# A change to a kernel

A Trainium2 kernel in Tile. Each change is traced through the code before it is run; then its result is given, and at the end why.

## The inputs

From the reference program:

~~~python
D_MODEL = 2048
BATCH = 1
SEQ = 256
DEPTH = 2
CHUNK = 64
Q_BLOCK = 128
D_MIX = D_MODEL
D_ATT = D_MIX // 2
D_SSM = D_MIX - D_ATT
N_HEADS = 8
HEAD_DV = D_ATT // N_HEADS
HEAD_DK = HEAD_DV // 2
SSM_GROUP = 16
N_GROUPS = D_SSM // SSM_GROUP
STATE = 64
N_BUCKETS = 32
MAX_DISTANCE = 128
EPS = 1e-6
NEG_INF = -1e30
D_IN = 4 * D_ATT + 2 * D_SSM
kernel_name = "hybrid_diffattn_s5_parallel_heads"
_drawn_inputs = setup_inputs
def setup_inputs(seed: int = 0) -> dict:
    key = jax.random.key(seed)
    ks = jax.random.split(key, 20)
    f32 = jnp.float32
    nrm = lambda k, shape, s: jax.random.normal(k, shape, f32) * s
    x = jax.random.normal(ks[0], (BATCH, SEQ, D_MODEL), f32)
    rel_bias = nrm(ks[1], (N_BUCKETS, N_HEADS), 0.1)
    pre_norm_g = 1.0 + nrm(ks[2], (DEPTH, D_MODEL), 0.02)
    post_norm_g = 1.0 + nrm(ks[3], (DEPTH, D_MODEL), 0.02)
    w_in = nrm(ks[4], (DEPTH, D_MODEL, D_IN), D_MODEL ** -0.5)
    lambda_q1 = nrm(ks[5], (DEPTH, HEAD_DK), 0.1)
    lambda_k1 = nrm(ks[6], (DEPTH, HEAD_DK), 0.1)
    lambda_q2 = nrm(ks[7], (DEPTH, HEAD_DK), 0.1)
    lambda_k2 = nrm(ks[8], (DEPTH, HEAD_DK), 0.1)
    subln_g = 1.0 + nrm(ks[9], (DEPTH, HEAD_DV), 0.02)
    ssm_a_re = -0.5 + nrm(ks[10], (DEPTH, N_GROUPS, STATE), 0.01)
    ssm_a_im = (math.pi * jnp.arange(STATE, dtype=f32))[None, None, :] + nrm(ks[11], (DEPTH, N_GROUPS, STATE), 0.01)
    ssm_log_dt = jax.random.uniform(ks[12], (DEPTH, N_GROUPS), f32, math.log(1e-3), math.log(1e-1))
    ssm_b_re = nrm(ks[13], (DEPTH, N_GROUPS, STATE, SSM_GROUP), (2 * SSM_GROUP) ** -0.5)
    ssm_b_im = nrm(ks[14], (DEPTH, N_GROUPS, STATE, SSM_GROUP), (2 * SSM_GROUP) ** -0.5)
    ssm_c_re = nrm(ks[15], (DEPTH, N_GROUPS, SSM_GROUP, STATE), (2 * STATE) ** -0.5)
    ssm_c_im = nrm(ks[16], (DEPTH, N_GROUPS, SSM_GROUP, STATE), (2 * STATE) ** -0.5)
    ssm_d = nrm(ks[17], (DEPTH, D_SSM), 1.0)
    w_glu = nrm(ks[18], (DEPTH, D_SSM, 2 * D_SSM), D_SSM ** -0.5)
    w_out = nrm(ks[19], (DEPTH, D_MIX, D_MODEL), D_MIX ** -0.5)
    return {"x": x, "rel_bias": rel_bias, "pre_norm_g": pre_norm_g, "post_norm_g": post_norm_g,
            "w_in": w_in, "lambda_q1": lambda_q1, "lambda_k1": lambda_k1,
            "lambda_q2": lambda_q2, "lambda_k2": lambda_k2, "subln_g": subln_g,
            "ssm_a_re": ssm_a_re, "ssm_a_im": ssm_a_im, "ssm_log_dt": ssm_log_dt,
            "ssm_b_re": ssm_b_re, "ssm_b_im": ssm_b_im, "ssm_c_re": ssm_c_re,
            "ssm_c_im": ssm_c_im, "ssm_d": ssm_d, "w_glu": w_glu, "w_out": w_out}
def setup_inputs(seed=0):
    import zlib
    import numpy as np
    out = dict(_drawn_inputs(seed))
    spreads = {}
    factors = {'subln_g': 2.802,
     'ssm_a_re': 8.0,
     'ssm_b_re': 3.039,
     'ssm_b_im': 3.097,
     'ssm_c_re': 3.063,
     'ssm_c_im': 3.01}
    for name, (base, spread) in spreads.items():
        noise = np.random.default_rng([zlib.crc32(name.encode()), seed]).standard_normal(out[name].shape)
        drawn = base * np.exp(spread * noise) if base else spread * noise
        out[name] = __import__('jax').numpy.asarray(drawn.astype(out[name].dtype))
    for name, factor in factors.items():
        out[name] = (out[name] * factor).astype(out[name].dtype)
    return out
~~~

## The kernel

This version passes the check below. Parts that the changes do not touch are left out, as marked.

~~~python
import math
from collections import deque
from contextlib import ExitStack
import concourse.bass as bass
import concourse.tile as tile
from concourse import mybir
from concourse._compat import with_exitstack
from concourse.masks import make_identity
F32 = mybir.dt.float32
F32R = mybir.dt.float32r
I32 = mybir.dt.int32
AF = mybir.ActivationFunctionType
ALU = mybir.AluOpType
AX = mybir.AxisListType
DEPTH = 2
D = 2048
HEADS = 8
NPAIR = 32
EPS = 1e-6
NK = 3.0 / 16.0
DK = math.sqrt(D)
NEG = -1e30
MAGIC = 12582912.0
SC = 70
Y0 = (81, 80)
GB = 2
W1 = 1
W2 = 6
PG = 1
CAP = 1500.0
RES = 0.0
SA = 51
SD = 2
SB = (75, 65)
SE = (2, 2)
PB = (80, 79)
PD = (1, 1)
F0 = 7
EB = 400
W3 = 4
WB = 1
LT = 6
LB = 2
SX = 144
NA = 2
TPS = ([(0, 1024), (1024, 1024)], [(0, 512), (512, 768), (1280, 768)])
WY = 2
UB = 1500
YS = (3, 3)
GELU_C = math.sqrt(2.0 / math.pi)
BUCKET_STARTS = [0, 1, 2, 3, 4, 5, 6, 7, 8, 12, 16, 23, 32, 46, 64, 91]
COL = {"q": 0, "k": 1024, "v": 2048, "za": 3072, "u": 4096, "zs": 5120}
@with_exitstack
def hybrid_trunk(ctx: ExitStack, tc, x, rel_bias, pre_norm_g, post_norm_g, w_in, lambda_q1, lambda_k1,
                 lambda_q2, lambda_k2, subln_g, ssm_a_re, ssm_a_im, ssm_log_dt, ssm_b_re, ssm_b_im,
                 ssm_c_re, ssm_c_im, ssm_d, w_glu, w_out, onehot, out):
    nc = tc.nc
    V, A, P, G, SY = nc.vector, nc.scalar, nc.tensor, nc.gpsimd, nc.sync
    cp = ctx.enter_context(tc.tile_pool(name="cp", bufs=1))
    rp = ctx.enter_context(tc.tile_pool(name="rp", bufs=1))
    wp = ctx.enter_context(tc.tile_pool(name="wp", bufs=5))
    sp = ctx.enter_context(tc.tile_pool(name="sp", bufs=3))
    tp = ctx.enter_context(tc.tile_pool(name="tp", bufs=3))
    t5 = ctx.enter_context(tc.tile_pool(name="t5", bufs=2))
    ty = ctx.enter_context(tc.tile_pool(name="ty", bufs=1))
    scp = ctx.enter_context(tc.tile_pool(name="sc", bufs=1))
    st = ctx.enter_context(tc.tile_pool(name="st", bufs=2))
    pa = ctx.enter_context(tc.tile_pool(name="pa", bufs=4, space=bass.MemoryType.PSUM))
    pb = ctx.enter_context(tc.tile_pool(name="pb", bufs=4, space=bass.MemoryType.PSUM))
    dp = ctx.enter_context(tc.tile_pool(name="dp", bufs=1, space=bass.MemoryType.DRAM))
    def R(i, name, dt=F32):
        return rp.tile([128, 2048], dt, tag=f"r{i}", name=name)
    def R56(name, dt=F32):
        return rp.tile([128, 4096], dt, tag="r56", name=name)
    def side(name):
        return pb.tile([128, 512], F32, tag="side", name=name)
    def acc(name):
        return pa.tile([128, 512], F32, tag="acc", name=name)
    def tmp(name):
        return tp.tile([128, 256], F32, tag="tmp", name=name)
    def tmp5(name):
        return t5.tile([128, 512], F32, tag="tmp5", name=name)
    load = [0.0]
    pload = [0.0]
    def tpose(o, i, idn):
        P.transpose(o, i, idn)
        pload[0] += 0.85 * i.shape[0]
    def cost(o):
        n = 1
        for d in o.shape[1:]:
            n *= d
        load[0] += 68 + n / 0.96
        return 68 + n / 0.96
    def mm4(o, l, r, start, stop):
        n, m = r.shape[-1], l.shape[-1]
        pload[0] += max(4 * n, 512) / 2.4 / (128 // max(m, 32)) * (1.0 if m > 64 else 1.7)
        mm(o, l, r, start, stop)
    def mm(o, l, r, start, stop):
        P.matmul(o, lhsT=l, rhs=r, start=start, stop=stop, skip_group_check=True)
    def joined(a, scale=1.0):
        s = tmp("join")
        act(s, a[:, 256:512], AF.Copy, scale=scale)
        stt(s, a[:, 0:256], scale, s, ALU.mult, ALU.add)
        return s
    def pmul(o, a, b):
        G.tensor_tensor(o, a, b, op=ALU.mult)
    def tt(o, a, b, op):
        V.tensor_tensor(o, a, b, op=op)
        return cost(o)
    def mul(o, a, b):
        return tt(o, a, b, ALU.mult)
    def stt(o, a, s, b, op0, op1):
        V.scalar_tensor_tensor(out=o, in0=a, scalar=s, in1=b, op0=op0, op1=op1)
        return cost(o)
    def ts(o, a, s1, s2, op0, op1=None):
        if op1 is None:
            V.tensor_scalar(o, a, s1, None, op0=op0)
        else:
            V.tensor_scalar(o, a, s1, s2, op0=op0, op1=op1)
        return cost(o)
    def act(o, i, f, **kw):
        A.activation(out=o, in_=i, func=f, **kw)
    ident = cp.tile([128, 128], F32, name="ident")
    ones = cp.tile([128, 128], F32, name="ones")
    eye16 = cp.tile([128, 16], F32, name="eye16")
    bias = cp.tile([128, HEADS, 256], F32, name="bias")
    prm = cp.tile([128, 50], F32, name="prm")
    apow = cp.tile([128, 2, 64, 4], F32, name="apow")
    a4s = cp.tile([128, 2, 64], F32, name="a4s")
    cf = cp.tile([128, 2, 64], F32, name="cf")
    nlam = cp.tile([128, 2], F32, name="nlam")
    rbc = cp.tile([128, 256], F32, name="rbc")
    rst = cp.tile([128, 2, 2], F32, name="rst")
    ssx = cp.tile([128, 2, 5], F32, name="ssx")
    sso = cp.tile([128, 2, 5], F32, name="sso")
    t0t = cp.tile([128, 8, 112], F32, name="t0t")
    t0 = cp.tile([128, 2, 4, 4, 32], F32, name="t0")
    tabs = dp.tile([128, 3072], F32, name="tabs")
    tab = dp.tile([8, 384], F32, name="tab")
    uds = dp.tile([128, 2048], F32, name="uds")
    xsave = dp.tile([256, D], F32, name="xsave")
    pre_g = [prm[:, 16 * l:16 * l + 16] for l in range(2)]
    dsk = [prm[:, 32 + 8 * l:40 + 8 * l] for l in range(2)]
    subg = [prm[:, 48 + l:49 + l] for l in range(2)]
    w_in_v = [w_in[l].rearrange("(k p) c -> p k c", p=128) for l in range(2)]
    w_glu_v = [w_glu[l].rearrange("(k p) c -> p k c", p=128) for l in range(2)]
    w_out_v = [w_out[l].rearrange("(k p) c -> p k c", p=128) for l in range(2)]
    chunks = []
    for l in range(DEPTH):
        chunks += [(l, "U4", n) for n in range(4)] + [(l, "u", b) for b in range(4, 8)]
        for seg in ("q", "k"):
            chunks += [(l, seg, b) for b in range(8)]
        for n in range(2):
            for seg in ("v", "za"):
                chunks += [(l, seg, 4 * n + j) for j in range(4)]
        for seg, n in (("zs", 8), ("glu", 8), ("out", 16)):
            chunks += [(l, seg, b) for b in range(n)]
    NCH = len(chunks)
    LAYER = NCH // DEPTH
    raw = {}
    split = {}
    def emit_dma(hs):
        if hs >= 2 * NCH:
            return
        l, seg, b = chunks[hs // 2]
        h = hs % 2
        t = wp.tile([128, 1024], F32, tag="raw", name="raw")
        raw[hs] = t
        if seg in ("u", "q", "k", "zs"):
            c0 = COL[seg] + 128 * b
            src = w_in_v[l][:, 8 * h:8 * h + 8, c0:c0 + 128]
        elif seg == "glu":
            c0 = 1024 * (1 - h) + 128 * b
            src = w_glu_v[l][:, :, c0:c0 + 128]
        elif seg == "U4":
            src = w_in_v[l][:, 4 * b + 2 * h:4 * b + 2 * h + 2, COL["u"]:COL["u"] + 512]
        elif seg == "out":
            k0, c0 = 4 * (b % 4) + 2 * h, 512 * (b // 4)
            src = w_out_v[l][:, k0:k0 + 2, c0:c0 + 512]
        else:
            k0, c0 = 4 * (b % 4) + 2 * h, COL[seg] + 512 * (b // 4)
            src = w_in_v[l][:, k0:k0 + 2, c0:c0 + 512]
        tv = t.rearrange("p (k c) -> p k c", k=src.shape[1])
        if hs == 0:
            for kk in range(2):
                SY.dma_start(out=tv[:, kk], in_=src[:, kk])
        else:
            SY.dma_start(out=tv, in_=src)
    weave = deque()
    late = {}
    urgent = deque()
    def fill(budget, force=False):
        while (budget > 0 and weave) or (urgent and (force or budget > 0)):
            if urgent:
# ... lines 195 to 204 left out
    def emit_hi(hs, halves=False):
# ... lines 206 to 214 left out
        elif hs == 2 * LAYER - LB:
            hold = rp.tile([128, 2048], F32R, tag="U", name="hold")
            hi = hold[:, 0:1024]
            late[hs] = hold[:, 1024:2048]
        else:
            hi = sp.tile([128, 1024], F32R, tag="hi", name="hi")
        for p in range(1 + halves):
            c = slice(512 * p, 512 * p + 512) if halves else slice(0, 1024)
            act(hi[:, c], raw[hs][:, c], AF.Copy)
        split[hs] = (hi, None)
    def emit_lo(hs, budget, halves=False):
# ... lines 226 to 228 left out
        lo = late[hs] if hs in late else sp.tile([128, 1024], F32R, tag="lo", name="lo")
        hf = hi.bitcast(F32)
        if (weave and budget > 0) or urgent:
            budget = UB if urgent else budget
            fill(budget / 3)
            for p in range(2):
                c = slice(512 * p, 512 * p + 512)
                tt(lo[:, c], src[:, c], hf[:, c], ALU.subtract)
                fill(budget / 3)
        elif halves:
            for p in range(2):
                c = slice(512 * p, 512 * p + 512)
                tt(lo[:, c], src[:, c], hf[:, c], ALU.subtract)
        else:
            tt(lo, src, hf, ALU.subtract)
        split[hs] = (hi, lo)
    def newton_ops(o, v, n, i=0):
        y = st.tile([128, n], F32, tag=f"nwy{n}{i}", name="nwy")
        h = st.tile([128, n], F32, tag=f"nwh{n}{i}", name="nwh")
        yield ts(y.bitcast(I32), v.bitcast(I32), -0.5, float(0x5F380000), ALU.mult, ALU.add)
        yield mul(h, y, y)
        yield mul(h, h, v)
        yield stt(h, h, -10.0 / 3.0, h, ALU.add, ALU.mult)
        yield ts(v, v, 9.0 / 64.0, None, ALU.mult)
        yield stt(y, h, 5.0, y, ALU.add, ALU.mult)
        yield mul(h, y, y)
        yield mul(h, h, v)
        yield stt(o, h, -3.0, y, ALU.add, ALU.mult)
    def newton(o, v, n):
        for _ in newton_ops(o, v, n):
            pass
    S = {}
    gens = []
    starts = {}
    def at(hs, g):
        starts.setdefault(hs, []).append(g)
    waiting = {}
    def advance(g):
        waiting.pop(g, None)
        try:
            r = next(g)
            if r:
                waiting[g] = r
        except StopIteration:
            gens.remove(g)
    def run_first(hs):
        gens.extend(starts.pop(hs, []))
        for g in list(gens):
            if g not in waiting:
                advance(g)
    def run_second():
        room = 4
        again = True
        while again:
            again = False
            for g in list(gens):
                if waiting.get(g, 9) <= room:
                    room -= waiting[g]
                    advance(g)
                    again = True
    def until(key):
        while key not in S:
            yield
# ... lines 292 to 295 left out
        G.dma_start(out=pt[0:64, 128:256], in_=ssm_a_re.rearrange("l (m g) p -> (l m) (g p)", g=2))
        G.dma_start(out=pt[64:128, 128:256], in_=ssm_a_im.rearrange("l (m g) p -> (l m) (g p)", g=2))
        G.dma_start(out=pt[0:64, 256:258], in_=ssm_log_dt.rearrange("l (m g) -> (l m) g", g=2))
        G.dma_start(out=bt[0:32, 0:384], in_=onehot)
        G.dma_start(out=bt[0:32, 384:392], in_=rel_bias)
        G.dma_start(out=bt[0:16, 1408:1536], in_=ssm_d.rearrange("l (k p) -> (l k) p", p=128))
        G.dma_start(out=bt[16:18, 1408:1536], in_=subln_g)
# ... lines 303 to 306 left out
    def params_gen():
# ... lines 308 to 312 left out
        yield 2
        ps = side("psp")
        tpose(ps[:, 0:128], pt[:, 128:256], ident)
        tpose(ps[:, 128:192], pt[0:64, 384:512], ident[0:64, 0:64])
        mm4(ps[0:8, 192:512], bt[0:32, 384:392], bt[0:32, 0:320], True, True)
        ps2 = side("psp2")
        mm4(ps2[0:8, 0:64], bt[0:32, 384:392], bt[0:32, 320:384], True, True)
        tpose(ps2[:, 64:82], bt[0:18, 1408:1536], ident[0:18, 0:18])
        w = pt[:, 512:].rearrange("p (a c) -> p a c", c=64)
        names = {}
        def T(nm):
            names.setdefault(nm, len(names))
            return w[:, names[nm]]
        act(T("ar"), ps[:, 0:64], AF.Copy)
        act(T("ai"), ps[:, 64:128], AF.Copy)
        act(T("ld"), ps[:, 128:192], AF.Copy)
        act(bt[0:8, 1024:1344], ps[0:8, 192:512], AF.Copy)
        act(bt[0:8, 1344:1408], ps2[0:8, 0:64], AF.Copy)
        act(prm[:, 32:50], ps2[:, 64:82], AF.Copy)
        weave.append(params_ops(T, bt))
        SY.dma_start(out=tab, in_=bt[0:8, 1024:1408])
# ... lines 334 to 341 left out
    def both(*gs):
        gs = list(gs)
        while gs:
            for g in list(gs):
                try:
                    yield next(g)
                except StopIteration:
                    gs.remove(g)
# ... lines 350 to 395 left out
        def cf_ops():
            yield ts(T("nr"), pr[0], 1.0, None, ALU.subtract)
            yield mul(T("den"), T("ar"), T("ar"))
            yield mul(T("d2"), T("ai"), T("ai"))
            yield tt(T("den"), T("den"), T("d2"), ALU.add)
            V.reciprocal(out=T("den"), in_=T("den"))
            yield cost(T("den"))
            for o, p, q, op in ((0, T("nr"), pi[0], ALU.add), (1, pi[0], T("nr"), ALU.subtract)):
                yield mul(T("d2"), p, T("ar"))
                yield mul(T("d3"), q, T("ai"))
                yield tt(T("d2"), T("d2"), T("d3"), op)
                yield mul(cf[:, o], T("d2"), T("den"))
        def pow_ops():
            for e, s, o in ((1, 0, 0), (2, 1, 0), (3, 1, 1)):
                yield mul(T("p2"), pr[s], pr[o])
                yield mul(T("p3"), pi[s], pi[o])
                yield tt(pr[e], T("p2"), T("p3"), ALU.subtract)
                yield mul(T("p2"), pr[s], pi[o])
                yield mul(T("p3"), pi[s], pr[o])
                yield tt(pi[e], T("p2"), T("p3"), ALU.add)
# ... lines 416 to 430 left out
    def prep_gen(l, slots, w_first):
        K = f"{l}"
# ... lines 433 to 449 left out
        for a in range(2):
            for hb in range(2):
                yield 1
                ps = side("psc")
                for j in range(4):
                    tpose(ps[:, 128 * j:128 * j + 128], cv[:, a, 4 * hb + j], ident)
                yield
                psv = ps.rearrange("p (m g c) -> p m g c", g=2, c=16)
                for d in range(2):
                    rows = slice(64 * d, 64 * d + 64)
                    act(cmv[rows, 16 * hb:16 * hb + 16, a, 16 * d:16 * d + 16], psv[rows, :, d], AF.Copy,
                        scale=1.0 if a == 0 else -1.0)
                    act(ccv[rows, a, 16 * hb:16 * hb + 16], psv[rows, :, d], AF.Copy)
        yield from until("pw")
        while l and not S["zfree"]:
            yield
        if l == 0:
            zb = rp.tile([128, 4096], F32, tag="big", name="zb")
# ... lines 468 to 473 left out
        if not w_first:
            weave.append(g_ops(l, ccv, tcn, gslots))
        yield from until("z" + K)
        yield 1
        ps = side("pst")
        zv = [z.rearrange("p (a m q) -> p a m q", a=2, m=16) for z in zt]
        for b in range(8):
            for a in range(2):
                for q in range(4):
                    m = 4 * b + q
                    mm4(ps[32 * q:32 * q + 32, 64 * b:64 * b + 64], cmv[:, m, a], zv[m // 16][:, a, m % 16],
                       a == 0, a == 1)
        yield
        act(t0t[:, :, 0:64], ps.rearrange("p (b q) -> p b q", b=8), AF.Copy)
        yield
        dd = tcn[:, 896:1024].rearrange("p (b c) -> p b c", b=8)
# ... lines 490 to 492 left out
        if not w_first:
            yield from until("g" + K)
        wi = []
        while l and not S["wfree"]:
            yield
        for b in range(8):
            if b % 4 == 0:
                wi.append(R(wslots[b // 4], "wi"))
            yield 1
            ps = side("psw")
            for pp in range(2):
                m = 4 * b + 2 * pp
# ... lines 505 to 507 left out
            yield
            psv = ps.rearrange("p (h a g q) -> p h a g q", h=2, a=2, g=2)
            wv = wi[b // 4].rearrange("p (b h r a q) -> p b h r a q", b=4, h=2, r=2, a=2)[:, b % 4]
            for r in range(2):
                for g in range(2):
                    act(wv[64 * g:64 * g + 64, :, r], psv[64 * r:64 * r + 64, :, :, g], AF.Copy)
            if l and b == WB - 1:
                for _ in range(WY):
# ... lines 516 to 520 left out
    def z_ops(l, bv, zt, tcn):
        cfl = [cf[:, a, 32 * l:32 * l + 32] for a in range(2)]
        apl = [apow[:, a, 32 * l:32 * l + 32, :] for a in range(2)]
        for hf in range(2):
            zv = zt[hf].rearrange("p (a m e c) -> p a m e c", a=2, m=16, e=4)
            zl = zv[:, :, :, 3]
            ms = slice(16 * hf, 16 * hf + 16)
            br, bi = bv[:, 0, ms], bv[:, 1, ms]
            cr = cfl[0][:, ms].unsqueeze(2).to_broadcast([128, 16, 16])
# ... lines 530 to 547 left out
    def g_ops(l, ccv, tcn, gslots):
# ... lines 549 to 552 left out
        for hf in range(2):
            gc = R(gslots[hf], "gc")
            gv = gc.rearrange("p (m a e c) -> p m a e c", m=16, a=2, e=4)
            ms = slice(16 * hf, 16 * hf + 16)
            cc = [ccv[:, a, ms].unsqueeze(2).to_broadcast([128, 16, 4, 16]) for a in range(2)]
            ap = [apl[a][:, ms].unsqueeze(3).to_broadcast([128, 16, 4, 16]) for a in range(2)]
# ... lines 559 to 564 left out
            yield stt(gv[:, :, 1], gv[:, :, 1], -1.0, tg, ALU.mult, ALU.subtract)
            gs.append(gc)
        S[f"gc{l}"] = gs
        S[f"g{l}"] = True
    def build(l, m):
        xt = S["xt"]
        pss = [side("psx")]
        pss.append(side("psx") if m == 0 else pss[0])
        for t in range(2):
            for i in range(2):
                k = 2 * m + i
                tpose(pss[i][:, 256 * i + 128 * t:256 * i + 128 * t + 128], xt[t][:, 128 * k:128 * k + 128], ident)
        for i in range(2):
            k = 2 * m + i
            act(S["hthi"][:, k], pss[i][:, 256 * i:256 * i + 256], AF.Copy, scale=pre_g[l][:, k:k + 1])
        for i in range(2):
            k = 2 * m + i
            stt(S["htlo"][:, k], pss[i][:, 256 * i:256 * i + 256], pre_g[l][:, k:k + 1],
                S["hthi"].bitcast(F32)[:, k], ALU.mult, ALU.subtract)
    def rstd_gen(l):
        xt = S["xt"]
        for n in range(4):
            for t in range(2):
                j = tmp5("junk")
                act(j, xt[t][:, 512 * n:512 * n + 512], AF.Square, accum_out=ssx[:, t, n:n + 1])
            yield
        dg = tmp("dg")
        def ops():
            v = st.tile([128, 2], F32, tag="nv", name="nv")
            V.tensor_reduce(out=v, in_=ssx, axis=AX.X, op=ALU.add)
            yield 70
            yield from newton_ops(rst[:, 0], v, 2)
            yield ts(rst[:, 1], rst[:, 0], -0.5 * NK * DK, None, ALU.mult)
            yield ts(rst[:, 0], rst[:, 0], -NK * DK, None, ALU.mult)
            for t in range(2):
                yield ts(dg[:, 128 * t:128 * t + 128], ident, rst[:, 0, t:t + 1], None, ALU.mult)
            S[f"rst{l}"] = True
        urgent.append(ops())
        yield from until(f"rst{l}")
        yield 1
        ps = side("psr")
        mm4(ps[:, 0:256], ones, dg, True, True)
        act(rbc, ps[:, 0:256], AF.Copy)
        S[f"rbc{l}"] = True
        yield
    def u_store(b0):
        cut = lambda t: t.rearrange("p (m b c) -> p m (b c)", m=4, b=8)[:, :, 64 * b0:64 * b0 + 256]
        SY.dma_start(out=cut(uds), in_=cut(S["u"]))
    def u_load(b0):
        src = uds.rearrange("(q g n) (m r) -> g m n q r", q=4, g=2, m=4)
        dst = S["U"].rearrange("p (q b) c -> p q (b c)", q=4)
        c = slice(64 * b0, 64 * b0 + 256)
        for g in range(2):
            for m in range(4):
                r = 64 * g + 16 * m
                SY.dma_start(out=dst[r:r + 16, :, c], in_=src[g, m, :, :, c])
    def s_gen(l):
        yield from until(f"wi{l}")
        H = rp.tile([128, 2, NPAIR, 64], F32, tag="big", name="H")
        S["H"] = H
        G.memset(H[:, :, :, 0:1], 0.0)
        U = S["U"]
        for b in range(8):
            while b >= 4 and not S["u2"]:
                yield
            yield 1
            ps = side("pss")
            wi = S[f"wi{l}"][b // 4]
            for q in range(4):
                for a in range(2):
                    for g in range(2):
                        rows = slice(64 * g, 64 * g + 64)
                        c = 256 * a + 64 * q
                        mm4(ps[rows, c:c + 64], wi[rows, b % 4, 2 * q + a], U[rows, 8 * q + b], True, True)
            yield
            psv = ps.rearrange("p (a q c) -> p a q c", a=2, q=4)
            act(H[:, :, 4 * b:4 * b + 4, 1:64], psv[:, :, :, 0:63], AF.Copy)
        yield
        weave.append(scan_ops(l))
    def scan_ops(l):
        H = S["H"]
        ar = apow[:, 0, 32 * l:32 * l + 32, 3].unsqueeze(1).to_broadcast([128, 2, 32])
        ai = a4s[:, :, 32 * l:32 * l + 32]
        for s in range(2, 64):
            t1 = scp.tile([128, 2, 32], F32, tag="sc1", name="sc1")
            t2 = scp.tile([128, 2, 32], F32, tag="sc2", name="sc2")
            yield mul(t1, H[:, :, :, s - 1], ar) + SC
            yield mul(t2, H[:, ::-1, :, s - 1], ai)
            yield tt(t1, t1, H[:, :, :, s], ALU.add) + SC
            yield tt(H[:, :, :, s], t1, t2, ALU.add) + SC
        S[f"h{l}"] = True
    def y_gen(l, j):
        if j >= GB:
            yield from until(f"ym{l}{j - GB}")
        if j == 1:
            yield from until(f"att{l}7")
        if j < GB:
            S[f"G{j % GB}"] = R((0, 2)[j], "gm")
            G.memset(S[f"G{j % GB}"], 0.0)
        H, U, gm = S["H"], S["U"], S[f"G{j % GB}"]
        for k in range(2):
            b = 2 * j + k
            gc = S[f"gc{l}"][b // 4].rearrange("p (m c) -> p m c", c=16)[:, 32 * (b % 4):32 * (b % 4) + 32]
            gmv = gm[:, 1024 * k:1024 * k + 1024].rearrange("p (m c) -> p m c", c=32)
            act(gmv[0:64, :, 0:16], gc[0:64], AF.Copy)
            G.tensor_copy(gmv[64:128, :, 16:32], gc[64:128])
        yield 2
        pw = []
        for k in range(2):
            pw.append(side("psu"))
            for i in range(4):
                tpose(pw[k][0:64, 128 * i:128 * i + 128], t0t[:, 2 * j + k, 48 - 16 * i:112 - 16 * i], ident)
        yield
        for k in range(2):
            psv = pw[k].rearrange("p (i q g c) -> p i q g c", i=4, g=2, c=16)
            tv = t0[:, k].rearrange("p q i c -> p i q c")
            for g in range(2):
                act(tv[64 * g:64 * g + 64, :, :, 16 * g:16 * g + 16], psv[0:64, :, :, g], AF.Copy)
        yield
        yield from until(f"h{l}")
        yield 1
        py = side("psy")
        for q in range(4):
            for a in range(3):
                for k in range(2):
                    b = 2 * j + k
                    po = py[64 * k:64 * k + 64, 128 * q:128 * q + 128]
                    if a < 2:
                        c = 1024 * k + 256 * q + 128 * a
                        mm4(po, H[:, a, 4 * b + q], gm[:, c:c + 128], a == 0, False)
                    else:
                        mm4(po, U[:, 8 * q + b], t0[:, k, q].rearrange("p i c -> p (i c)"), False, True)
        S[f"ym{l}{j}"] = True
        yield
        yt = ty.tile([128, 1024], F32, tag="y", name="y")
        y, sq = yt[:, 0:512], yt[:, 512:1024]
        pv = py.rearrange("p (q i c) -> p i q c", q=4, i=4)
        cut = lambda t: t.rearrange("p (i q c) -> p i q c", q=4, i=4)
        act(cut(y), pv, AF.Copy)
        act(cut(sq), pv, AF.Square, scale=math.sqrt(0.044715))
        stt(sq, sq, 1.0, y, ALU.add, ALU.mult)
        yield
        act(sq, sq, AF.Tanh, scale=GELU_C)
        stt(y, sq, 1.0, y, ALU.add, ALU.mult)
        if j == 0:
            S["gg"] = R56("gg", F32R)
        yield
        yield 1
        pg = side("psg")
        for i in range(4):
            tpose(pg[:, 128 * i:128 * i + 128], y[:, 128 * i:128 * i + 128], ident)
        yield
        hv, lv = (S["gg"].rearrange("p (b s c i) -> p s i b c", b=8, s=2, i=4)[:, s, :, 2 * j:2 * j + 2] for s in range(2))
        yv = pg.rearrange("p (i b c) -> p i b c", i=4, b=2)
        act(hv, yv, AF.Copy)
        tt(lv, yv, hv.bitcast(F32), ALU.subtract)
        S[f"y{l}{j}"] = True
    BLK = (slice(256, 384), slice(0, 256))
    def soft_gen(l, h):
        q, k = S["q"], S["k"]
        if h == 0:
            S["att"] = R(2, "att")
            S["as"] = st.tile([128, 3, 16], F32, tag="as", name="as")
        w_ = S["att"][:, 384 * (h % 4):384 * (h % 4) + 384]
        e_ = S["att"][:, 1536:1920]
        s1 = S["as"]
        yield 2
        lg = [side("lga"), side("lgb")]
        for o, t in ((0, 1), (256, 0)):
            n = 128 * t + 128
            for m in range(2):
                rows = slice(64 * m, 64 * m + 64)
                mm4(lg[m][:, o:o + n], q[rows, 256 * h + 128 * t:256 * h + 128 * t + 128], k[rows, 256 * h:256 * h + n], True, True)
        yield
        mx = st.tile([128, 4], F32, tag="mx", name="mx")
        sm = st.tile([128, 4], F32, tag="sm", name="sm")
        for m, p in enumerate((w_, e_)):
            for b, bb in enumerate((slice(128, 256), slice(0, 256))):
                V.tensor_tensor_reduce(out=p[:, BLK[b]], in0=lg[m][:, BLK[b]], in1=bias[:, h, bb], op0=ALU.add,
                                       op1=ALU.min, scale=-1.0, scalar=3e38, accum_out=mx[:, 2 * m + b:2 * m + b + 1])
                cost(p[:, BLK[b]])
        for m, p in enumerate((w_, e_)):
            for b in range(2):
                j = 2 * m + b
                act(p[:, BLK[b]], p[:, BLK[b]], AF.Exp, scale=-1.0, bias=mx[:, j:j + 1], accum_out=sm[:, j:j + 1])
        yield
        rc = s1[:, 0:2, 2 * h:2 * h + 2]
        V.reciprocal(out=rc, in_=sm.rearrange("p (m b) -> p m b", m=2))
        load[0] += 72
        cc = st.tile([128, 2], F32, tag="cc", name="cc")
# ... lines 755 to 758 left out
    def pv_gen(l, h):
        yield from until(f"w{l}{h}")
        v, za, s1 = S["v"], S["za"], S["as"]
        w_ = S["att"][:, 384 * (h % 4):384 * (h % 4) + 384]
        yield 1
        ps = side("pwt")
        for j in range(3):
            tpose(ps[:, 128 * j:128 * j + 128], w_[:, 128 * j:128 * j + 128], ident)
        yield
        wt = scp.tile([128, 384], F32, tag="wt", name="wt")
        act(wt, ps[:, 0:384], AF.Copy)
        yield 1
        po = side("po")
        vv = v.rearrange("p (t c) -> p t c", t=2)[:, :, 128 * h:128 * h + 128]
        mm4(po[:, 0:128], wt[:, 256:384], vv[:, 0], True, True)
        mm4(po[:, 128:256], wt[:, 0:128], vv[:, 0], True, False)
        mm4(po[:, 128:256], wt[:, 128:256], vv[:, 1], False, True)
        yield
        for b in range(2):
            j = tmp("junk")
            act(j[:, 0:128], po[:, 128 * b:128 * b + 128], AF.Square, accum_out=s1[:, 2, 2 * h + b:2 * h + b + 1])
        zv = za.rearrange("p (t c) -> p t c", t=2)[:, :, 128 * h:128 * h + 128]
        mul(zv, zv, po[:, 0:256].rearrange("p (t c) -> p t c", t=2))
        S[f"att{l}{h}"] = True
        if h % 4 == 3:
            w = slice(2 * (h - 3), 2 * (h - 3) + 8)
            sc = st.tile([128, 8], F32, tag=f"scal{h // 4}", name="scal")
            lam_init = 0.8 - 0.6 * math.exp(-0.3 * l)
            def ops():
                a = st.tile([128, 8], F32, tag="a8", name="a8")
                yield mul(a, s1[:, 2, w], s1[:, 0, w])
                yield stt(a, a, 1.0 / 128, s1[:, 0, w], ALU.mult, ALU.mult)
                yield ts(a, a, EPS, None, ALU.add)
                yield from newton_ops(sc, a, 8)
                yield stt(sc, sc, -NK * (1.0 - lam_init), s1[:, 0, w], ALU.mult, ALU.mult)
                yield mul(sc.rearrange("p (h t) -> p h t", t=2), sc.rearrange("p (h t) -> p h t", t=2),
                          rst[:, 1].unsqueeze(1).to_broadcast([128, 4, 2]))
                S[f"scal{l}{h // 4}"] = sc
            yield
            urgent.append(ops())
    def attfin_gen(l, h):
        yield from until(f"scal{l}{h // 4}")
        sc = S[f"scal{l}{h // 4}"]
        za = S["za"]
        for t in range(2):
            c = slice(1024 * t + 128 * h, 1024 * t + 128 * h + 128)
            act(za[:, c], za[:, c], AF.Copy, scale=sc[:, 2 * (h % 4) + t:2 * (h % 4) + t + 1])
        yield
        yield 1
        ps = side("psf")
        for t in range(2):
            tpose(ps[:, 128 * t:128 * t + 128], za[:, 1024 * t + 128 * h:1024 * t + 128 * h + 128], ident)
        yield
        act(S["mxhi"][:, h], ps[:, 0:256], AF.Copy, scale=subg[l])
        stt(S["mxlo"][:, h], ps[:, 0:256], subg[l], S["mxhi"].bitcast(F32)[:, h], ALU.mult, ALU.subtract)
        yield
    def evac(l, seg, b, ac):
        if seg in ("U4", "u"):
            yield from until(f"rbc{l}")
            for j, a in enumerate(ac):
                bb = j if seg == "U4" else b
# ... lines 820 to 823 left out
        elif seg == "v":
            for t in range(2):
                c0 = 1024 * t + 512 * (b // 4)
                act(S["v"][:, c0:c0 + 512], ac[t], AF.Copy, scale=rst[:, 0, t:t + 1])
        elif seg == "za":
            th = []
            for t in range(2):
                th.append(tmp5("th"))
                act(th[t], ac[t], AF.Tanh, scale=rst[:, 1, t:t + 1])
            yield
            for t in range(2):
                c0 = 1024 * t + 512 * (b // 4)
                stt(S["za"][:, c0:c0 + 512], th[t], 1.0, ac[t], ALU.add, ALU.mult)
        elif seg == "zs":
            z = tmp("z")
            th = tmp("thz")
            pmul(z, joined(ac[0]), rbc)
            act(th, z, AF.Tanh, scale=0.5)
            yield
            stt(S["zs"][:, 256 * b:256 * b + 256], th, 1.0, z, ALU.add, ALU.mult)
        elif seg == "glu":
            th = tmp("thg")
            act(th, joined(ac[0]), AF.Tanh, scale=0.25)
            val = joined(ac[1])
            yield
            stt(th, th, 1.0, S["zs"][:, 256 * b:256 * b + 256], ALU.add, ALU.mult)
            stt(th, val, 0.125, th, ALU.mult, ALU.mult)
            act(S["mxhi"][:, 8 + b], th, AF.Copy)
            yield
            tt(S["mxlo"][:, 8 + b], th, S["mxhi"].bitcast(F32)[:, 8 + b], ALU.subtract)
        elif seg == "out":
            n = b // 4
            for t in range(2):
                j = tmp5("junk")
                act(j, ac[t], AF.Square, accum_out=sso[:, t, n:n + 1])
            if n == 3:
                for t in range(2):
                    act(S["mg"][:, t, 1536:2048], ac[t], AF.Copy, scale=-NK * DK)
                return
            for t in range(2):
                stt(S["mg"][:, t, 512 * n:512 * n + 512], ac[t], -NK * DK, S["pg"][:, 512 * n:512 * n + 512], ALU.mult, ALU.mult)
        yield
    def main(hs, only=None):
# ... lines 867 to 869 left out
        if seg == "U4":
# ... lines 871 to 874 left out
            def first(kk, j):
                k = 4 * b + 2 * h + kk
                o, c = S["acc"][j], slice(128 * j, 128 * j + 128)
                if k < 2:
                    mm(o[:, 0:256], hv[:, kk, c], S["hthi"][:, k], k == 0, False)
                    mm(o[:, 0:256], hv[:, kk, c], S["htlo"][:, k], False, False)
                else:
                    mm(o, hv[:, kk, c], S["ht"][:, k], False, False)
            def rest(kk, j):
                k = 4 * b + 2 * h + kk
                mm(S["acc"][j][:, 0:256], lv[:, kk, 128 * j:128 * j + 128], S["hthi"][:, k], False, k == 15)
            if b == 3 and h == 1:
                for j in range(4):
# ... lines 888 to 896 left out
        elif seg in ("u", "q", "k", "zs"):
            if h == 0:
                S["acc"] = [side("acu") if i % LAYER == 4 else acc("ac")]
            o = S["acc"][0]
            hv = hi.rearrange("p (k c) -> p k c", k=8)
            lv = lo.rearrange("p (k c) -> p k c", k=8)
            for kk in range(8):
                mm(o, hv[:, kk], S["ht"][:, 8 * h + kk], h + kk == 0, False)
            for kk in range(8):
                mm(o[:, 0:256], lv[:, kk], S["hthi"][:, 8 * h + kk], False, h == 1 and kk == 7)
            done = h == 1
        elif seg == "glu":
# ... lines 909 to 915 left out
            for k in range(8):
                mm(o, hv[:, k], S["gg"][:, 512 * k:512 * k + 512], k == 0, False)
            for k in range(8):
                mm(o[:, 0:256], lv[:, k], gg[:, k, 0], False, k == 7)
            done = h == 1
        else:
# ... lines 922 to 927 left out
            if only is not None:
                done = False
                order = ((0, only), (1, only))
            else:
                order = ((0, 0), (1, 0), (0, 1), (1, 1)) if done else ((0, 0), (0, 1), (1, 0), (1, 1))
            for g in (order[0:2], order[2:4]):
                for rest in (False, True):
                    for kk, t in g:
                        k = 4 * (b % 4) + 2 * h + kk
                        o = S["acc"][t]
                        c = slice(128 * t, 128 * t + 128)
                        if rest:
                            mm(o, ah[:, k, c], lv[:, kk], False, k == 15)
                        else:
                            mm(o, ah[:, k, c], hv[:, kk], k == 0, False)
                            mm(o, al[:, k, c], hv[:, kk], False, False)
        if done:
            S["done"] = evac(l, seg, b, S["acc"])
    def norm_ops(t):
        v = st.tile([128, 1], F32, tag=f"nv{t}", name="nv")
        V.tensor_reduce(out=v, in_=sso[:, t], axis=AX.X, op=ALU.add)
        yield
        yield from newton_ops(S["rs2"][:, t:t + 1], v, 1, t)
    def rowend(t):
        j = tmp5("junk")
        act(j, S["acc"][t], AF.Square, accum_out=sso[:, t, 3:4])
        act(S["mg"][:, t, 1536:2048], S["acc"][t], AF.Copy, scale=-NK * DK)
        for _ in norm_ops(t):
            pass
    def late_mg(eng, ts=(0, 1)):
        for t in ts:
            eng.tensor_tensor(S["mg"][:, t, 1536:2048], S["mg"][:, t, 1536:2048], S["pg"][:, 1536:2048], op=ALU.mult)
    def add_ops(l, t, pieces, store):
        xt, mg = S["xt"], S["mg"]
        for c0, n in pieces:
            c = slice(c0, c0 + n)
            stt(xt[t][:, c], mg[:, t, c], S["rs2"][:, t:t + 1], xt[t][:, c], ALU.mult, ALU.add)
            if store:
                dst = out[0] if l == DEPTH - 1 else xsave
                SY.dma_start(out=dst[128 * t:128 * t + 128, c], in_=xt[t][:, c])
            yield
    def residual(l, c0, n):
        for t in range(2):
            for _ in add_ops(l, t, [(c0, n)], True):
                pass
    def hooks(l, s):
# ... lines 974 to 985 left out
        if s == 96:
            mx = rp.tile([128, 2, 16, 256], F32R, tag="ht", name="mx")
# ... lines 988 to 991 left out
        if s == 112:
            S["mg"] = rp.tile([128, 2, D], F32, tag="big", name="mg")
        if s == 96 and l + 1 < DEPTH:
            S["prep"] = prep_gen(l + 1, (8, (8, 2), (4, 3)), False)
            at(cur[0], S["prep"])
        if s == 124:
# ... lines 998 to 1001 left out
        if s == 11:
            S["U"] = rp.tile([128, NPAIR, 64], F32, tag="U", name="U")
# ... lines 1004 to 1008 left out
            at(cur[0], s_gen(l))
        S["u2"] = s >= 20
        S["zfree"] = s >= 113
        S["wfree"] = l > 0
        for h in range(8):
            if s == (SA + SD * h if h < 4 else SB[l] + SE[l] * (h - 4)):
                at(cur[0], soft_gen(l, h))
            if s == (63 + h if h < 4 else PB[l] + PD[l] * (h - 4)):
                at(cur[0], pv_gen(l, h))
        for j in range(4):
            if s == Y0[l] + YS[l] * j:
                at(cur[0], y_gen(l, j))
        for h in range(8):
            if s == 96 + h:
                at(cur[0], attfin_gen(l, h))
    def warm(n):
        w = acc("warm")
        for _ in range(n):
            mm(w[:, 0:128], ones, ones, True, True)
    cur = [0]
    BUDS = (2250.0, 2200.0)
    with tc.manual_schedule():
        V.memset(ones, 1.0)
        make_identity(nc, ident)
        V.memset(ssx[:, :, 4:5], EPS * D)
        V.memset(sso[:, :, 4:5], EPS * D)
        S["xt"] = [R(0, "xt0"), R(1, "xt1")]
        def load_x(n):
            for t in range(2):
                SY.dma_start(out=S["xt"][t][:, 512 * n:512 * n + 512], in_=x[0, 128 * t:128 * t + 128, 512 * n:512 * n + 512])
        act(cf[:, 0, 0:2], ones[:, 0:2], AF.Tanh)
        load_params()
        load_x(0)
        emit_dma(0)
        emit_dma(1)
        load_x(1)
        emit_dma(2)
        load_x(2)
        emit_dma(3)
        emit_dma(4)
        load_x(3)
        G.memset(t0t, 0.0)
        G.memset(t0, 0.0)
        warm(6)
        ps = side("psg")
        P.transpose(ps[:, 0:32], S["pt"][0:32, 0:128], ident[0:32, 0:32])
        act(prm[:, 0:32], ps[:, 0:32], AF.Copy)
        warm(W1)
        at(PG, params_gen())
        at(2, prep_gen(0, (3, (1, 7), (4, 8)), True))
        S["done"] = None
        bal = 0.0
        for hs in range(2 * NCH):
            cur[0] = hs
            i, h = divmod(hs, 2)
            l, s = divmod(hs, 2 * LAYER)
            load[0] = pload[0] = 0.0
            if s == 0:
                if S["done"] is not None:
                    for _ in S["done"]:
                        pass
                    S["done"] = None
                if l:
                    S["rs2"] = st.tile([128, 2], F32, tag="rs2", name="rs2")
                    rowend(0)
                    for _ in add_ops(l - 1, 0, [(0, 512)], False):
                        pass
                    for q in range(hs - LB, hs):
                        main(q, 1)
                S["ht"] = rp.tile([128, 16, 2, 256], F32R, tag="ht", name="ht")
                S["hthi"], S["htlo"] = S["ht"][:, :, 0], S["ht"][:, :, 1]
                if l:
                    S["wfree"] = True
                    for _ in range(NA):
                        advance(S["prep"])
                    warm(W3)
                    rowend(1)
                    for _ in add_ops(l - 1, 1, [(0, 256), (256, 256)], False):
                        pass
                build(l, 0)
                if not l:
                    emit_hi(0, True)
                    emit_lo(0, 0, True)
                build(l, 1)
                if l:
# ... lines 1094 to 1114 left out
            run_first(hs)
            bal = min(bal, CAP) + BUDS[l] + pload[0] - load[0] - 1130
            load[0] = 0.0
            emit_lo(hs + 2, 0 if s >= SX else min(bal, EB) if s < F0 else bal - RES)
            bal -= max(0.0, load[0] - 1130)
            held = hs in late or 2 * LAYER - LB <= hs < 2 * LAYER
            main(hs, 0 if held else None)
            pload[0] = 0.0
            run_second()
            bal += pload[0]
            if s < 6:
                build(l, s + 2)
        S["rs2"] = st.tile([128, 2], F32, tag="rs2", name="rs2")
# ... lines 1128 to 1136 left out
_INS = ["x", "rel_bias", "pre_norm_g", "post_norm_g", "w_in", "lambda_q1", "lambda_k1", "lambda_q2", "lambda_k2",
        "subln_g", "ssm_a_re", "ssm_a_im", "ssm_log_dt", "ssm_b_re", "ssm_b_im", "ssm_c_re", "ssm_c_im", "ssm_d",
        "w_glu", "w_out"]
_OUTS = [((1, 256, 2048), "float32")]
def _onehot(np):
    o = np.zeros((32, 384), np.float32)
    for r in range(383):
        rel = r - 255
        n = abs(rel)
        b = max(i for i, s in enumerate(BUCKET_STARTS) if s <= n)
        o[b + (16 if rel > 0 else 0), r] = 1.0
    return o
def kernel(**inputs):
    import numpy as _np
    import concourse.bacc as _bacc
    import concourse.tile as _tile
    from concourse import mybir as _mybir
    from concourse.bass_utils import run_bass_kernel_spmd as _run
    nc = _bacc.Bacc("TRN2", target_bir_lowering=False, num_devices=1)
    arrays, args = {}, []
    for name in _INS:
        a = _np.ascontiguousarray(inputs[name])
        arrays[f"in_{name}_dram"] = a
        args.append(nc.dram_tensor(f"in_{name}_dram", a.shape, _mybir.dt.from_np(a.dtype), kind="ExternalInput").ap())
    a = _onehot(_np)
    arrays["in_onehot_dram"] = a
    args.append(nc.dram_tensor("in_onehot_dram", a.shape, _mybir.dt.from_np(a.dtype), kind="ExternalInput").ap())
    for i, (shape, dtype) in enumerate(_OUTS):
        dt = _mybir.dt.from_np(_np.dtype(dtype))
        args.append(nc.dram_tensor(f"out_{i}_dram", shape, dt, kind="ExternalOutput").ap())
# ... lines 1167 to 1171 left out
~~~

## The check

Each version is built for the chip and then run in the instruction-level simulator with its race detector on. The run must end, and the outputs must be finite and agree with the reference within bounds. A version can fail by a data race, a semaphore race, a deadlock, NaN or inf, wrong values, a read of memory that it has not written, or a refusal by the build. The simulator fills memory that was never written with NaN and refuses most reads of bytes that still belong to an earlier tile. Tile gives a tile its slot at its first write; tiles of one tag take their slots in the order in which the code first writes them, while other ready work may be reordered; a deadlock over slots is found when the kernel is built. The race detector takes semaphore waits and drains, with what follows from them, as order. Queue order serves between TensorE's matmuls and transposes, except in the row-tile case below; on another engine it does not order a compute instruction's write after an earlier compute instruction's read, whatever the distance. It also counts as data races, when nothing orders them, two engines on one PSUM bank and 32-partition quadrant, reads included; two matmuls from different row tiles of one tiling mode into one bank and quadrant; and two Pool instructions in which different Q7 cores both read or both write the same 16 partitions, the cores being counted from each operand's start partition. A wait on an engine's compute instruction covers its earlier compute instructions. Most reads of SBUF or PSUM bytes last written under another tensor's name are refused, padding included.

## Change 1, to the kernel above

~~~diff
--- before.py
+++ after.py
@@ -22,8 +22,7 @@
 NEG = -1e30
 MAGIC = 12582912.0
 SC = 70
-Y0 = (81, 80)
-GB = 2
+Y0 = (78, 78)
 W1 = 1
 W2 = 6
 PG = 1
@@ -134,7 +133,7 @@
     ssx = cp.tile([128, 2, 5], F32, name="ssx")
     sso = cp.tile([128, 2, 5], F32, name="sso")
     t0t = cp.tile([128, 8, 112], F32, name="t0t")
-    t0 = cp.tile([128, 2, 4, 4, 32], F32, name="t0")
+    t0 = cp.tile([128, 2, 2, 4, 4, 16], F32, name="t0")
     tabs = dp.tile([128, 3072], F32, name="tabs")
     tab = dp.tile([8, 384], F32, name="tab")
     uds = dp.tile([128, 2048], F32, name="uds")
@@ -654,20 +653,10 @@
             yield tt(H[:, :, :, s], t1, t2, ALU.add) + SC
         S[f"h{l}"] = True
     def y_gen(l, j):
-        if j >= GB:
-            yield from until(f"ym{l}{j - GB}")
-        if j == 1:
-            yield from until(f"att{l}7")
-        if j < GB:
-            S[f"G{j % GB}"] = R((0, 2)[j], "gm")
-            G.memset(S[f"G{j % GB}"], 0.0)
-        H, U, gm = S["H"], S["U"], S[f"G{j % GB}"]
-        for k in range(2):
-            b = 2 * j + k
-            gc = S[f"gc{l}"][b // 4].rearrange("p (m c) -> p m c", c=16)[:, 32 * (b % 4):32 * (b % 4) + 32]
-            gmv = gm[:, 1024 * k:1024 * k + 1024].rearrange("p (m c) -> p m c", c=32)
-            act(gmv[0:64, :, 0:16], gc[0:64], AF.Copy)
-            G.tensor_copy(gmv[64:128, :, 16:32], gc[64:128])
+        H, U = S["H"], S["U"]
+        gc = S[f"gc{l}"][j // 2].rearrange("p (k q a c) -> p k q a c", k=4, q=4, a=2)[:, 2 * (j % 2):2 * (j % 2) + 2]
+        if j > 1:
+            yield from until(f"ym{l}{j - 2}")
         yield 2
         pw = []
         for k in range(2):
@@ -677,31 +666,34 @@
         yield
         for k in range(2):
             psv = pw[k].rearrange("p (i q g c) -> p i q g c", i=4, g=2, c=16)
-            tv = t0[:, k].rearrange("p q i c -> p i q c")
+            tv = t0[:, j % 2, k].rearrange("p q i c -> p i q c")
             for g in range(2):
-                act(tv[64 * g:64 * g + 64, :, :, 16 * g:16 * g + 16], psv[0:64, :, :, g], AF.Copy)
+                act(tv[64 * g:64 * g + 64], psv[0:64, :, :, g], AF.Copy)
         yield
         yield from until(f"h{l}")
-        yield 1
-        py = side("psy")
+        yield 2
+        py = [side("psy"), side("psz")]
         for q in range(4):
             for a in range(3):
                 for k in range(2):
                     b = 2 * j + k
-                    po = py[64 * k:64 * k + 64, 128 * q:128 * q + 128]
-                    if a < 2:
-                        c = 1024 * k + 256 * q + 128 * a
-                        mm4(po, H[:, a, 4 * b + q], gm[:, c:c + 128], a == 0, False)
-                    else:
-                        mm4(po, U[:, 8 * q + b], t0[:, k, q].rearrange("p i c -> p (i c)"), False, True)
+                    for g in range(2):
+                        rows = slice(64 * g, 64 * g + 64)
+                        po = py[g][64 * k:64 * k + 64, 64 * q:64 * q + 64]
+                        if a < 2:
+                            mm(po, H[rows, a, 4 * b + q], gc[rows, k, q, a], a == 0, False)
+                        else:
+                            mm(po, U[rows, 8 * q + b], t0[rows, j % 2, k, q].rearrange("p i c -> p (i c)"), False, True)
+                        pload[0] += 45
         S[f"ym{l}{j}"] = True
         yield
         yt = ty.tile([128, 1024], F32, tag="y", name="y")
         y, sq = yt[:, 0:512], yt[:, 512:1024]
-        pv = py.rearrange("p (q i c) -> p i q c", q=4, i=4)
-        cut = lambda t: t.rearrange("p (i q c) -> p i q c", q=4, i=4)
-        act(cut(y), pv, AF.Copy)
-        act(cut(sq), pv, AF.Square, scale=math.sqrt(0.044715))
+        for g in range(2):
+            pv = py[g][:, 0:256].rearrange("p (q i c) -> p i q c", q=4, i=4)
+            cut = lambda t: t.rearrange("p (i q g c) -> p i q g c", q=4, i=4, g=2)[:, :, :, g]
+            act(cut(y), pv, AF.Copy)
+            act(cut(sq), pv, AF.Square, scale=math.sqrt(0.044715))
         stt(sq, sq, 1.0, y, ALU.add, ALU.mult)
         yield
         act(sq, sq, AF.Tanh, scale=GELU_C)
@@ -1048,7 +1040,6 @@
         emit_dma(4)
         load_x(3)
         G.memset(t0t, 0.0)
-        G.memset(t0, 0.0)
         warm(6)
         ps = side("psg")
         P.transpose(ps[:, 0:32], S["pt"][0:32, 0:128], ident[0:32, 0:32])
~~~

### Trace

1. Hunks in order.
 - Constants: `Y0` goes from (81, 80) to (78, 78), and `GB` is removed.
 - `t0` becomes [128, 2, 2, 4, 4, 16]: 1024 fp32 per partition, the same bytes as [128, 2, 4, 4, 32].
 - The start of `y_gen` loses `gm` (tags r0 and r2), its memset, the two copies and the `att{l}7` wait. `gc` is now a view of the `gc{l}` tiles, and the `ym` wait uses `j - 2`.
 - The `t0` fill uses index `j % 2`.
 - The matmuls take two `side` tiles, `psy` and `psz`, with `yield 2`, and contract 64 rows each.
 - The evacuation loops over g.
 - `G.memset(t0, 0.0)` is removed.

2. Leftover names: is `GB` or `gm` still used? In the printed lines only `y_gen` used them, and both uses are removed. `t0` keeps its name. Space does not grow.

3. The `gc` view. `g_ops` lays each tile out as `p (m a e c)` with m=16, a=2, e=4, c=16. The new view is `(k q a c)` with k=4, q=4, a=2, leaving c=64, which is (e c). The m index is 4*(b%4)+q.
 - j=0: tile 0, k slice 0:2, so b=0,1.
 - j=1: tile 0, slice 2:4, so b=2,3.
 - j=3: tile 1, slice 2:4, so b=6,7.

 `gc[rows, k, q, a]` is therefore [64, 64] with the same elements that the old copy put in columns 1024k+256q+128a.

4. Is the contraction split the same sum? The old `gm` held rows 0:64 only in columns 0:16 of each 32, and rows 64:128 only in 16:32, the rest zero. Output g therefore summed only over rows 64g..64g+63. The new `H[rows, a, 4 * b + q]` against `gc[rows, ...]` sums exactly those. `U[rows, 8 * q + b]` against `t0[rows, ...]` does the same for the third term. The zeros are no longer read, so both memsets may go.

5. Is `t0` fully written before it is read? `tv` is [128, i, q, c=16] for parity and k. For g=0,1, `act(tv[64 * g:64 * g + 64], psv[0:64, :, :, g], AF.Copy)` writes [64, 4, 4, 16]. With k=0,1 that is all 512 elements per partition of the parity half. Source `pw[k][0:64]` gets four transposes, all 512 columns. j=2 rewrites parity 0 after `ym{l}0`, so emission follows j=0's reads, and Tile adds the wait.

6. PSUM bits. `po` is `py[g][64k:64k+64, 64q:64q+64]`. In bank g, quadrants of k, the order is q=0 with a=0 (start), 1, 2, then q=1 with a=0. The start at q=1 clears the bits of q=0 (the Trainium skill's PSUM page: bank times quadrants, bits only), but q=0 is complete. k=0 and k=1 use different quadrants. At q=3 the columns reach 256, which is what the evacuation reads. No group is cut.

7. Row tiles. g=0 reads rows 0:64 and g=1 reads rows 64:128, two row tiles. Do they meet in one bank and quadrant? g=0 writes only `psy` and g=1 only `psz`, and two live `side` tiles are separate one-bank slots. The PSUM page's collision needs a shared bank, so none arises. A slot's next writer waits for the ACT evacuation, which followed the matmuls. K=64, M=64, N=64 in fp32 at starts 0 and 64 are legal operands.

8. Evacuation. `py[g][:, 0:256]` as (q i c) has c=16. The destination `(i q g c)` selects g, and columns 128i+32q+16g+c equal the old (i q c=32). For g=0 and 1 all of `y` and `sq` is written before `stt(sq, ...)`. The final `hv`, `lv` layout is unchanged.

9. Side slots. A run_second has `room = 4` against four `side` buffers. `psu` costs 2 and `psy`/`psz` cost 2, and each pair is read at that generator's next run_first. At most four are open, and each has its reader emitted before the next round. The count closes.

10. Timeline, if `h0` is set by s=80.
 - j=0: `psu` at 78, `t0` fill at 79, check of `h` at 80, matmuls in the second half of 80, `yt` written at 81, tanh at 82, `pg` transposes in the second half of 83, `gg` written at 84.
 - j=1 starts at 81. Layer 0's room there goes to pv4 (1), soft7 (2) and pv5 (1), so `psu` slips to 82 or later and `yt` is written at 85 or later.
 - j=3 starts at 87, does its matmuls in 90 and ends near 94. `glu` starts at s=96, so `gg` is complete.

11. Early `gg`: does it hit a tile still read in r56? Its first write is at 84. soft7, the last reader of q and k, starts at 81 and gets its room there. Even if q and k live in r56 (the hook lines are left out), their reads are emitted before 84.

12. Later `gc` reads. j=3 reads `gc[1]` at about 89, where the old copy ran at about 90. Layer 1's prep, which takes slot 8, starts at s=96. Nothing printed claims r4, r8 or r3 in between. `S["gc{l}"]` must exist at 78 instead of 81. The scan is appended to `weave` at the end of `s_gen`. Where `g_ops` is queued for layer 0 is partly left out.

13. The `ty` pool has bufs=1. Can j=1 write `yt` before j=0's `pg` transposes are emitted? The old `att{l}7` wait held j=1 back (att7 at about 85). It is gone. In layer 1, pv5 and pv6 leave room 2 at s=81, so j=1 does `psu` at 81 and can write `yt` at 84. j=0 transposes in the second half of 83 only if `h1` is ready at 80. A gap of exactly three suffices. If `h` came several steps late, both would pass together, and j=1's first write would stand ahead of j=0's tanh on ACT: a deadlock.

14. When is `h` ready? The scan is 62 steps of 4*135+3*70, about 750 ns, or 46 us. The allowance is about 1120 ns per half-step plus PE credit, so about 41 half-steps. It starts after `wi{l}` and `u2` (s=20), so not before about 26. That gives about 70 at the earliest, with `za` and softmax work adding several. `fill` is partly left out, so the exact step cannot be fixed, but 80 is plausibly met.

15. Weighing. Layout, bits, banks, row tiles and writes all close. The riskiest new access is the 64-row matmul pair, closed by `po = py[g][64 * k:64 * k + 64, ...]`, which keeps each row tile in its own bank. What remains is the scan finishing several steps later than step 80, which would give a slot deadlock. The forecast is a pass with that reserve.

Verdict before the run: it passes the check (chance of passing: 72 in 100).

### Result

The version deadlocked.

~~~text
DeadlockException: Deadlock detected!
Tile raw_3628 (needed by I-3629, InstDMACopy from kernel.py::187) is waiting for a slot of tag 'raw' (without tag= or offset=, a tile's tag is its name) of pool 'wp' (bufs=5); all of that tag's slots are held by raw_3270, raw_3316, raw_3392, raw_3442, raw_3579.
Tile y_3590 (needed by I-3591, InstActivation from kernel.py::121) is waiting for a slot of tag 'y' (without tag= or offset=, a tile's tag is its name) of pool 'ty' (bufs=1); all of that tag's slots are held by y_3584.
Tile psu_3623 (needed by I-3624, InstMatmult from kernel.py::85) is waiting for a slot of tag 'side' of pool 'pb' (bufs=4); all of that tag's slots are held by po_3614, psu_3618, psy_3529, psz_3530.
If the tiles on a line above must be live at the same time, raise bufs= for their tag or give some of them another tag.
  line 1158, in kernel: with _tile.TileContext(nc) as tc:
~~~

## Trying a fix

Step 13 names this fault: y_3590 is j=1's `yt`, y_3584 is j=0's, psy_3529 and psz_3530 are j=1's unread pair. A repair must hold j's matmuls until j-1 is ready to transpose, without delaying `gg` beyond step 96; hence one bare `yield` goes too.

~~~diff
--- before.py
+++ after.py
@@ -672,4 +672,6 @@
         yield
         yield from until(f"h{l}")
+        if j:
+            yield from until(f"yt{l}{j - 1}")
         yield 2
         py = [side("psy"), side("psz")]
@@ -701,5 +703,5 @@
         if j == 0:
             S["gg"] = R56("gg", F32R)
-        yield
+        S[f"yt{l}{j}"] = True
         yield 1
         pg = side("psg")
~~~

`gens` keeps j-1 ahead of j, so its transposes get room before j's matmuls, and j writes `yt` one step later. With matmuls at 84, 86, 88 and 90, `gg` ends at 93, before `glu` at 96. One round needs at most 1+2 `side` tiles from these two generators. The build stopped before any values were computed, so the row-tile sums stay untested, and layer 1's scan could end late. A pass is likely. Chance of passing: 83 in 100.

The patched version passed the check.

The pass confirms that the deadlock is gone and that values and races hold; the patched version was not run on a chip. The patch cures the fault. It gives up emitting j's matmuls before j-1's tanh. "must hold j's matmuls" is too strong: a second `ty` buffer, if space allows, could also serve. Holding only the `yt` write would keep `psy` and `psz` open longer than step 9 counts. The steps 84 to 93 assume layer 0 and an `h0` that is ready by 84, which rests on the left-out lines of `fill`. No run tested either hunk alone.

## Why change 1 failed

The deciding rule comes from the check: Tile gives a tile its slot at its first write, and tiles of one tag are first written in code order. With one buffer and the engine's order fixed, as by `tc.manual_schedule()` here, a second first write cannot be served when it stands, on its engine, ahead of an instruction that the first tile's last reads need. Here j=1's first write on ACT stands ahead of j=0's tanh, which j=0's transposes on TensorE need. Before the change, `if j == 1: yield from until(f"att{l}7")` spaced the first two instances without ordering them, and `Y0` gave layer 0's scan three more steps.

On a chip. The build stops while the instructions are being ordered, so no program exists and nothing reaches a chip.

The trace in hindsight. Step 13 reached the mechanism. Step 14 then dismissed it: "80 is plausibly met". Nothing printed orders `h{l}` before j=0 arrives, and step 13 itself showed that a gap of exactly three leaves no slack.

The scan sum holds: 4·134.7 + 3·70 ≈ 749 ns, times 62, about 46 us, roughly 41 half-steps at 1120 ns. `bal` also subtracts `load[0]`, part of the work that step 14 counts as several more steps. Each `soft_gen` charges four reductions, 2·(201 + 335) ≈ 1072 ns, nearly a whole half-step, while its four `mm4` calls credit 2·(427 + 213) ≈ 1280 ns through `pload[0]`, and `CAP` limits what is carried over. Layer 1 gets only 1070 ns before such credit.

With part of `fill` left out, the printed lines fix neither that `h{l}` is ready by step 80 nor that it is late. The message shows that j=0's matmuls did not come at step 80: `y_3584` and `y_3590` are six numbers apart, the tile itself, four `act` calls and one `stt`, so j=0 and j=1 reached their writes in the same `run_first`, and j=1 starts only at 81. The verdict needed a printed ordering line, such as the key that the patched version adds, not a timing estimate.

Step 9's count closes for grants only; it did not ask whether the readers could run.

To carry over. When generators share a tag with fewer slots than they have tiles, assume that one late event may release several of them at once. Check that the last reads of the tile that holds the slot do not queue, directly or through what they need, behind the later tile's first write. A start offset in steps is no ordering once both wait on one key.
